# A change to a kernel

A Trainium2 kernel in Tile. Each change is traced through the code before it is run; then its result is given, and at the end why.

## The inputs

From the reference program:

~~~python
D_MODEL = 1024
BATCH = 1
SEQ = 512
DEPTH = 2
N_MIXERS = 2
RMS_EPS = 1e-6
GM_CHUNK = 128
GM_WIDTH = 2 * D_MODEL
GM_GROUPS = 8
GM_GROUP_DIM = GM_WIDTH // GM_GROUPS
RET_QK_DIM = 256
RET_HEADS = D_MODEL // RET_QK_DIM
RET_V_DIM = 2 * D_MODEL // RET_HEADS
RET_CHUNK = 128
ROPE_BASE = 10000.0
D_FF = 4 * D_MODEL
N_A = (DEPTH + 1) // 2
N_B = DEPTH // 2
kernel_name = "hybrid_gmlp_retention_trunk"
_drawn_inputs = setup_inputs
def setup_inputs(seed: int = 0) -> dict:
    key = jax.random.key(seed)
    ks = jax.random.split(key, 16)
    f32 = jnp.float32
    nrm = lambda k, shape, scale: jax.random.normal(k, shape, f32) * scale
    return {
        "x": nrm(ks[0], (BATCH, SEQ, D_MODEL), 1.0),
        "norm_mix_g": 1.0 + nrm(ks[1], (DEPTH, D_MODEL), 0.02),
        "norm_ffn_g": 1.0 + nrm(ks[2], (DEPTH, D_MODEL), 0.02),
        "a_w_in": nrm(ks[3], (N_A, D_MODEL, 2 * GM_WIDTH), D_MODEL ** -0.5),
        "a_b_in": nrm(ks[4], (N_A, 2 * GM_WIDTH), 0.02),
        "a_v_norm_g": 1.0 + nrm(ks[5], (N_A, GM_WIDTH), 0.02),
        "a_w_s": nrm(ks[6], (N_A, GM_GROUPS, GM_CHUNK, GM_CHUNK), GM_CHUNK ** -0.5),
        "a_b_s": 1.0 + nrm(ks[7], (N_A, GM_GROUPS, GM_CHUNK), 0.02),
        "a_w_out": nrm(ks[8], (N_A, GM_WIDTH, D_MODEL), GM_WIDTH ** -0.5),
        "b_w_in": nrm(ks[9], (N_B, D_MODEL, 2 * RET_HEADS * (RET_QK_DIM + RET_V_DIM)), D_MODEL ** -0.5),
        "b_head_norm_g": 1.0 + nrm(ks[10], (N_B, RET_HEADS * RET_V_DIM), 0.02),
        "b_w_out": nrm(ks[11], (N_B, RET_HEADS * RET_V_DIM, D_MODEL), (RET_HEADS * RET_V_DIM) ** -0.5),
        "mlp_w1": nrm(ks[12], (DEPTH, D_MODEL, D_FF), D_MODEL ** -0.5),
        "mlp_w2": nrm(ks[13], (DEPTH, D_FF, D_MODEL), D_FF ** -0.5),
        "final_norm_g": 1.0 + nrm(ks[14], (D_MODEL,), 0.02),
    }
def setup_inputs(seed=0):
    import zlib
    import numpy as np
    out = dict(_drawn_inputs(seed))
    spreads = {}
    factors = {'a_b_in': 2.947,
     'a_v_norm_g': 16.573,
     'a_b_s': 18.127,
     'b_head_norm_g': 147.601,
     'final_norm_g': 23.462,
     'norm_ffn_g': 4.578}
    for name, (base, spread) in spreads.items():
        noise = np.random.default_rng([zlib.crc32(name.encode()), seed]).standard_normal(out[name].shape)
        drawn = base * np.exp(spread * noise) if base else spread * noise
        out[name] = __import__('jax').numpy.asarray(drawn.astype(out[name].dtype))
    for name, factor in factors.items():
        out[name] = (out[name] * factor).astype(out[name].dtype)
    return out
~~~

## The kernel

This version passes the check below.

~~~python
from contextlib import ExitStack
import numpy as np
import concourse.bass as bass
import concourse.tile as tile
from concourse import bass_utils, mybir
from concourse.masks import make_identity
from concourse._compat import with_exitstack
F32 = mybir.dt.float32
F32R = mybir.dt.float32r
I32 = mybir.dt.int32
AF = mybir.ActivationFunctionType
ALU = mybir.AluOpType
PSUM = bass.MemoryType.PSUM
P = 128
T = 512
D = 1024
KD = D // P
NT = T // P
FF = 4096
GW = 2048
H = 4
DK = 256
DV = 512
EPS = 1e-6
GELU_C = 0.7978845608028654
GELU_K = 0.044715
class Raw:
    def __init__(self, src, parts=1):
        self.src, self.parts, self.tile, self.done = src, parts, None, 0
class Piece:
    def __init__(self, raw, view, shape):
        self.raw, self.view, self.shape = raw, view, shape
        self.hi = self.lo = None
def pieces_f(w, rows, cols):
    out = []
    for c in range(cols[0], cols[1], 256):
        raw = Raw(w[rows[0] : rows[1], c : c + 256].rearrange("(k p) n -> p k n", p=P))
        for i in range(2):
            out.append(Piece(raw, (slice(None), slice(None), slice(i * P, (i + 1) * P)), [P, 8, P]))
    return out
def pieces_t(w, rows, cols, parts=1):
    out = []
    for r in range(rows[0], rows[1], 512):
        raw = Raw(w[r : r + 512, cols[0] : cols[1]].rearrange("(k p) n -> p k n", p=P), parts)
        for i in range(2):
            out.append(Piece(raw, (slice(None), slice(2 * i, 2 * i + 2), slice(None)), [P, 2, 512]))
    return out
def pieces_o(w, rows, cols):
    out = []
    for c in range(cols[0], cols[1], 512):
        raw = Raw(w[rows[0] : rows[1], c : c + 512].rearrange("(k p) n -> p k n", p=P))
        for i in range(2):
            out.append(Piece(raw, (slice(None), slice(None), slice(i * 256, (i + 1) * 256)), [P, 4, 256]))
    return out
@with_exitstack
def trunk(ctx, tc, x, norm_mix_g, norm_ffn_g, a_w_in, a_b_in, a_v_norm_g, a_w_s, a_b_s, a_w_out,
          b_w_in, b_head_norm_g, b_w_out, mlp_w1, mlp_w2, final_norm_g, trig, decay, out):
    nc = tc.nc
    ctx.enter_context(tc.manual_schedule())
    keep = ctx.enter_context(tc.tile_pool(name="keep", bufs=1))
    wts = ctx.enter_context(tc.tile_pool(name="wts", bufs=3))
    bigp = ctx.enter_context(tc.tile_pool(name="bigp", bufs=10))
    work = ctx.enter_context(tc.tile_pool(name="work", bufs=2))
    psum = ctx.enter_context(tc.tile_pool(name="psum", bufs=6, space=PSUM))
    RAW_BUFS, LOOK = 2, 3
    def big(shape, dt, name):
        return bigp.tile(shape, dt, tag="big", name=name)
    def tmp(name, tag, bufs=2):
        return work.tile([P, T], F32, tag=tag, name=name, bufs=bufs)
    def zt(name):
        return tmp(name, "z", 4)
    def z2t(name):
        return tmp(name, "z2", 4)
    def acc(name):
        return psum.tile([P, 512], F32, tag="acc", name=name, bufs=6)
    def mis(name):
        return psum.tile([P, 512], F32, tag="mis", name=name, bufs=2)
    def f32(ap):
        return ap.bitcast(F32)
    xT = [keep.tile([P, T], F32, name=f"xT{k}") for k in range(KD)]
    hH = [keep.tile([P, T], F32R, name=f"hH{k}") for k in range(KD)]
    hL = [keep.tile([P, T], F32R, name=f"hL{k}") for k in range(KD)]
    ident = keep.tile([P, P], F32, name="ident")
    onesr = keep.tile([P, P], F32R, name="onesr")
    rows = keep.tile([P, P], F32, name="rows")
    gT = keep.tile([P, 80], F32, name="gT")
    wide = keep.tile([P, D], F32, name="wide")
    rbc, r2bc = wide[:, 0:T], wide[:, T:D]
    r4 = keep.tile([P, NT], F32, name="r4")
    rh4 = keep.tile([P, NT], F32, name="rh4")
    vgh = keep.tile([P, 16], F32, name="vgh")
    make_identity(nc, ident)
    nc.gpsimd.memset(rows, 1.0)
    vecs = [
        norm_mix_g.rearrange("l (k p) -> (l k) p", p=P),
        norm_ffn_g.rearrange("l (k p) -> (l k) p", p=P),
        a_v_norm_g.rearrange("l (k p) -> (l k) p", p=P),
        b_head_norm_g.rearrange("l (k p) -> (l k) p", p=P),
        a_b_in[0:1, 0:GW].rearrange("l (k p) -> (l k) p", p=P),
    ]
    rows2 = keep.tile([16, P], F32, name="rows2")
    nc.scalar.dma_start(out=rows2, in_=vecs[0])
    nc.scalar.copy(out=onesr, in_=rows)
    MIX, FFN, VG, HG, BU = 0, 16, 32, 48, 64
    order, steps, raws, pending = [], [], [], []
    pos = {"raw": 0, "piece": 0, "low": 0, "done": 0}
    def load_part(r):
        if r.tile is None:
            r.tile = wts.tile([P] + list(r.src.shape[1:]), F32, tag="raw", name=f"raw{raws.index(r)}", bufs=RAW_BUFS)
        s = r.src.shape[1] // r.parts
        i = r.done
        nc.sync.dma_start(out=r.tile[:, i * s : (i + 1) * s, :], in_=r.src[:, i * s : (i + 1) * s, :])
        r.done += 1
    def load_raws(upto):
        while pos["raw"] < min(upto, len(raws)):
            r = raws[pos["raw"]]
            while r.done < r.parts:
                load_part(r)
            pos["raw"] += 1
    def prep_tiles(i):
        p = order[i]
        p.hi = wts.tile(p.shape, F32R, tag="wH", name=f"wH{i}", bufs=4)
        p.lo = wts.tile(p.shape, F32R, tag="wL", name=f"wL{i}", bufs=3)
    def prep(upto, low=None):
        low = upto if low is None else low
        while pos["piece"] < min(upto, len(order)):
            p = order[pos["piece"]]
            load_raws(raws.index(p.raw) + RAW_BUFS)
            prep_tiles(pos["piece"])
            nc.scalar.copy(out=p.hi, in_=p.raw.tile[p.view])
            pos["piece"] += 1
        while pos["low"] < min(low, len(order)):
            p = order[pos["low"]]
            nc.vector.tensor_sub(out=p.lo, in0=p.raw.tile[p.view], in1=f32(p.hi))
            pos["low"] += 1
    def launch(g):
        if next(g, "end") != "end":
            pending.append(g)
    def advance():
        for g in list(pending):
            if next(g, "end") == "end":
                pending.remove(g)
    def flush():
        while pending:
            advance()
    def refill():
        n = pos["done"]
        prep(n + (LOOK if n >= 4 else 1), n + (LOOK - 1 if n >= 4 else 1))
    def step(fn, *ps):
        for p in ps:
            order.append(p)
            if p.raw not in raws:
                raws.append(p.raw)
        steps.append((fn, ps))
    def do(fn):
        step(lambda: fn())
    def mm3(ps, ah, al, bh, bl, start, stop):
        nc.tensor.matmul(ps, lhsT=ah, rhs=bh, start=start, stop=False)
        nc.tensor.matmul(ps, lhsT=ah, rhs=bl, start=False, stop=False)
        nc.tensor.matmul(ps, lhsT=al, rhs=bh, start=False, stop=stop)
    state = {}
    def norm_chunk(k, gcol):
        norm_split(k, gcol)
        squares(k, gcol)
    def norm_split(k, gcol):
        g = gT[:, gcol + k : gcol + k + 1]
        nc.vector.tensor_scalar_mul(hH[k], xT[k], g)
        nc.vector.scalar_tensor_tensor(out=hL[k], in0=xT[k], scalar=g, in1=f32(hH[k]), op0=ALU.mult, op1=ALU.subtract)
    def squares(k, gcol):
        if k == 0:
            state["ssq"] = tmp(f"ssq{gcol}", "ssq", 1)
            nc.scalar.activation(state["ssq"], xT[k], AF.Square)
        else:
            sq = tmp(f"sq{gcol}_{k}", "sq")
            nc.scalar.activation(sq, xT[k], AF.Square)
            nc.gpsimd.tensor_tensor(out=state["ssq"], in0=state["ssq"], in1=sq, op=ALU.add)
    def rsqrt(dst, a, n, name):
        y, t = [work.tile([P, n], F32, tag=f"rs{i}_{n}", name=f"{name}_{i}", bufs=2) for i in range(2)]
        nc.vector.tensor_scalar(out=t.bitcast(I32), in0=a.bitcast(I32), scalar1=1, scalar2=None, op0=ALU.logical_shift_right)
        nc.vector.tensor_scalar(out=y.bitcast(I32), in0=t.bitcast(I32), scalar1=-1.0, scalar2=float(0x5F3759DF - (1 << 31)), op0=ALU.mult, op1=ALU.add)
        for i in range(3):
            nc.vector.tensor_mul(t, y, y)
            nc.vector.scalar_tensor_tensor(out=t, in0=t, scalar=0.5, in1=a, op0=ALU.mult, op1=ALU.mult)
            nc.vector.scalar_tensor_tensor(out=dst if i == 2 else y, in0=t, scalar=1.5, in1=y, op0=ALU.subtract, op1=ALU.mult)
    def over_tokens(v):
        return v.unsqueeze(2).broadcast_to([P, NT, P])
    def by_token(v):
        return v.rearrange("p (n j) -> p n j", j=P)
    diag_mask = ident.unsqueeze(1).broadcast_to([P, NT, P])
    def split(src, name, low=nc.vector):
        tag = "uz" if src.shape[1] == T else "small"
        hi, lo = [work.tile(list(src.shape), F32R, tag=tag, name=f"{name}_{i}", bufs=2) for i in range(2)]
        nc.scalar.copy(out=hi, in_=src)
        low.tensor_tensor(out=lo, in0=src, in1=f32(hi), op=ALU.subtract)
        return hi, lo
    def stats(ssq, dst, scale, name):
        hi, lo = split(ssq, f"st_{name}", nc.gpsimd)
        yield
        ps = mis(f"st_{name}")
        nc.tensor.matmul(ps, lhsT=onesr, rhs=hi, start=True, stop=False)
        nc.tensor.matmul(ps, lhsT=onesr, rhs=lo, start=False, stop=True)
        own = tmp(f"own_{name}", "uz")
        a = work.tile([P, NT], F32, tag="ms", name=f"ms_{name}", bufs=2)
        nc.vector.tensor_tensor(out=by_token(own), in0=by_token(ps), in1=diag_mask, op=ALU.mult)
        nc.vector.tensor_reduce(out=a, in_=by_token(own), op=ALU.add, axis=mybir.AxisListType.X)
        nc.vector.tensor_scalar(out=a, in0=a, scalar1=scale, scalar2=EPS, op0=ALU.mult, op1=ALU.add)
        rsqrt(dst, a, NT, f"rs_{name}")
        yield
    def spread(src, dst, name):
        d = []
        for part in split(src, f"sp_{name}"):
            dg = work.tile([P, T], F32R, tag="uz", name=f"dg{len(d)}_{name}", bufs=2)
            nc.vector.tensor_tensor(out=by_token(dg), in0=diag_mask, in1=over_tokens(f32(part)), op=ALU.mult)
            d.append(dg)
        yield
        ps = mis(f"bc_{name}")
        nc.tensor.matmul(ps, lhsT=onesr, rhs=d[0], start=True, stop=False)
        nc.tensor.matmul(ps, lhsT=onesr, rhs=d[1], start=False, stop=True)
        nc.scalar.copy(out=dst, in_=ps)
    def norm(name, wide=True, square=False):
        yield from stats(state["ssq"], r4, 1.0 / D, name)
        if wide:
            yield from spread(r4, rbc, name)
            if square:
                nc.scalar.activation(r2bc, rbc, AF.Square)
    def mm_f(p, ps, bH, bL, ks, last):
        for k in ks:
            mm3(ps, p.hi[:, k, :], p.lo[:, k, :], bH[k], bL[k], k == 0, k == last)
    def mm_o(p, t, ps, bH, bL):
        ts = slice(t * P, (t + 1) * P)
        for k in range(4):
            mm3(ps, p.hi[:, k, ts], p.lo[:, k, ts], bH[:, k, :], bL[:, k, :], k == 0, k == 3)
    def feat(p, bufs, evac, name, behind=None):
        def run(p):
            ps = acc(name)
            mm_f(p, ps, *bufs(), range(8), 7)
            advance()
            refill()
            if behind:
                behind()
            launch(evac(ps))
        step(run, p)
    def feat_late(p, q, evacs, name):
        def run(p, q):
            pa, pb = acc(f"{name}a"), acc(f"{name}b")
            flush()
            for r, ps in ((p, pa), (q, pb)):
                mm_f(r, ps, hH, hL, range(7), 7)
            for r, ps in ((p, pa), (q, pb)):
                mm_f(r, ps, hH, hL, [7], 7)
            advance()
            refill()
            launch(evacs[0](pa))
            launch(evacs[1](pb))
        step(run, p, q)
    def tokens(plist, bufs, evac, name, behind=None, last=None):
        accs = {}
        behind = behind or {}
        def one(i):
            def run(p):
                if i == 0:
                    for n in range(NT):
                        accs[n] = acc(f"{name}_{n}")
                aH, aL = bufs()
                for n in range(NT):
                    s = slice(n * P, (n + 1) * P)
                    for k in range(2):
                        kk = 2 * i + k
                        mm3(accs[n], aH[kk][:, s], aL[kk][:, s], p.hi[:, k, :], p.lo[:, k, :], kk == 0, kk == 7)
                advance()
                refill()
                if i in behind:
                    behind[i]()
                if i == 3:
                    for n in range(NT):
                        launch(evac(n, accs[n]))
            return run
        for i, p in enumerate(plist[:2] if last else plist):
            step(one(i), p)
        if last:
            step(lambda *ps: last(bufs, accs, evac, *ps), *plist[2:])
    def hs():
        return hH, hL
    win = a_w_in[0]
    v_raw, gu, yH, yL, bx = {}, {}, {}, {}, {}
    ssqv = keep.tile([P, NT, 4], F32, name="ssqv")
    rs4 = keep.tile([P, NT], F32, name="rs4")
    xr2 = [big([P, 2, NT, 256], F32, f"xr{b}") for b in range(2)]
    xb = x.rearrange("o (n p) d -> p (o n) d", p=P)
    def load_x(b, h=None):
        s = slice(0, 256) if h is None else slice(h * P, (h + 1) * P)
        nc.sync.dma_start(out=xr2[b // 2][:, b % 2, :, s], in_=xb[:, :, b * 256 + s.start : b * 256 + s.stop])
    def load_a():
        bx["v"] = big([P, GW], F32, "bvb")
        nc.sync.dma_start(out=bx["v"], in_=a_b_in[0, GW : 2 * GW].partition_broadcast(P))
        bx["ws"] = big([P, 2, 8, P], F32, "ws")
        nc.sync.dma_start(out=bx["ws"][:, 0], in_=a_w_s[0].rearrange("g t s -> t g s"))
    def columns(src, lo, hi):
        n = hi - lo
        ps = mis(f"g_t{lo}")
        nc.tensor.transpose(ps[:, 0:n], src[0:n, :], ident[0:n, 0:n])
        nc.vector.tensor_copy(gT[:, lo:hi], ps[:, 0:n])
    def x_chunk(k, first=None):
        ps = (mis, acc)[k // 2 % 2](f"xt{k}")
        for n in range(NT):
            nc.tensor.transpose(ps[:, n * P : (n + 1) * P], xr2[k // 4][:, k // 2 % 2, n, (k % 2) * P : (k % 2 + 1) * P], ident)
        if first:
            g = gT[:, MIX + k : MIX + k + 1]
            first[0]()
            nc.vector.tensor_scalar_mul(hH[k], ps, g)
            first[1]()
            nc.vector.scalar_tensor_tensor(out=hL[k], in0=ps, scalar=g, in1=f32(hH[k]), op0=ALU.mult, op1=ALU.subtract)
            nc.scalar.copy(out=xT[k], in_=ps)
        else:
            nc.scalar.copy(out=xT[k], in_=ps)
            norm_split(k, MIX)
    def ws_prep():
        w = bx["ws"]
        for i in range(2):
            ps = mis(f"wst{i}")
            for g in range(4):
                nc.tensor.transpose(ps[:, g * P : (g + 1) * P], w[:, 0, 4 * i + g, :], ident)
            nc.scalar.copy(out=w[:, 1, 4 * i : 4 * i + 4, :], in_=ps.rearrange("p (g t) -> p g t", t=P))
        nc.gpsimd.affine_select(out=w[:, 1], in_=w[:, 1], pattern=[[0, 8], [1, P]], compare_op=ALU.is_ge, fill=0.0, base=0, channel_multiplier=-1)
        bsh = bx["bs"] = w[:, 0]
        nc.sync.dma_start(out=bsh, in_=a_b_s[0].partition_broadcast(P))
        nc.gpsimd.tensor_scalar(out=bsh, in0=bsh, scalar1=0.5, scalar2=None, op0=ALU.mult)
        nc.gpsimd.tensor_scalar(out=vgh, in0=gT[:, VG : VG + 16], scalar1=0.5, scalar2=None, op0=ALU.mult)
    def gelu2(dst, z, z2):
        nc.vector.scalar_tensor_tensor(out=z2, in0=z2, scalar=1.0 / GELU_K, in1=z, op0=ALU.add, op1=ALU.mult)
        nc.scalar.activation(z2, z2, AF.Tanh, scale=GELU_C * GELU_K)
        yield
        nc.vector.scalar_tensor_tensor(out=dst, in0=z2, scalar=1.0, in1=z, op0=ALU.add, op1=ALU.mult)
    def evac_v(j):
        def ev(n, ps):
            if n == 0:
                v_raw[j] = big([P, NT, 512], F32, f"v{j}")
            z, z2 = zt(f"vz{j}_{n}"), z2t(f"vs{j}_{n}")
            nc.vector.scalar_tensor_tensor(out=z, in0=ps, scalar=r4[:, n : n + 1], in1=bx["v"][:, j * 512 : (j + 1) * 512], op0=ALU.mult, op1=ALU.add)
            nc.scalar.activation(z2, z, AF.Square)
            yield
            yield from gelu2(v_raw[j][:, n, :], z, z2)
            nc.scalar.activation(z2, v_raw[j][:, n, :], AF.Square, accum_out=ssqv[:, n, j : j + 1])
        return ev
    def v_stats():
        s = work.tile([P, NT], F32, tag="ms", name="ssv", bufs=2)
        a = work.tile([P, NT], F32, tag="ms2", name="msv", bufs=1)
        nc.vector.tensor_reduce(out=s, in_=ssqv, op=ALU.add, axis=mybir.AxisListType.X)
        nc.vector.tensor_scalar(out=a, in0=s, scalar1=0.25 / GW, scalar2=EPS, op0=ALU.mult, op1=ALU.add)
        rsqrt(rs4, a, NT, "rs_v")
        nc.vector.tensor_scalar_mul(rs4, rs4, 0.5)
        v_scale(0)
    def v_scale(j):
        for n in range(NT):
            v = v_raw[j][:, n, :]
            nc.scalar.activation(v, v, AF.Copy, scale=rs4[:, n : n + 1])
    def evac_u(f):
        def ev(ps):
            j, c = f // 4, f % 4
            if c == 0:
                gu[j] = big([P, 4, T], F32, f"gu{j}")
            z, z2 = zt(f"uz{f}"), z2t(f"us{f}")
            nc.vector.tensor_mul(z, ps, rbc)
            nc.scalar.activation(z, z, AF.Identity, bias=gT[:, BU + f : BU + f + 1])
            nc.scalar.activation(z2, z, AF.Square)
            yield
            yield from gelu2(gu[j][:, c, :], z, z2)
        return ev
    def gate(f):
        j, c, g = f // 4, f % 4, f // 2
        ps = mis(f"sg{f}")
        for n in range(NT):
            nc.tensor.matmul(ps[:, n * P : (n + 1) * P], lhsT=v_raw[j][:, n, c * P : (c + 1) * P], rhs=bx["ws"][:, 1, g, :], start=True, stop=True)
        def gen():
            if c == 0:
                yH[j] = big([P, 4, T], F32R, f"yH{j}")
                yL[j] = big([P, 4, T], F32R, f"yL{j}")
            s = zt(f"sg{f}")
            nc.vector.scalar_tensor_tensor(
                out=s.rearrange("p (n t) -> p n t", t=P),
                in0=ps.rearrange("p (n t) -> p n t", t=P),
                scalar=vgh[:, f : f + 1],
                in1=bx["bs"][:, g : g + 1, :].broadcast_to([P, NT, P]),
                op0=ALU.mult,
                op1=ALU.add,
            )
            nc.gpsimd.tensor_tensor(out=s, in0=s, in1=gu[j][:, c, :], op=ALU.mult)
            yield
            nc.scalar.copy(out=yH[j][:, c, :], in_=s)
            yield
            nc.vector.tensor_sub(out=yL[j][:, c, :], in0=s, in1=f32(yH[j][:, c, :]))
        launch(gen())
    def evac_x(gcol=None, scaled=False):
        def ev(i, ps):
            if scaled:
                t = tmp(f"xs{i}", "uz")
                nc.vector.tensor_mul(t, ps, r2bc)
                nc.vector.tensor_add(xT[i], xT[i], t)
            else:
                nc.vector.tensor_add(xT[i], xT[i], ps)
            if gcol is not None:
                norm_chunk(i, gcol)
        return ev
    def out_piece(p, i, h, name, gcol=None, before=None, behind=None):
        ev = evac_x(gcol)
        def run(p):
            if before:
                before()
            for t in range(2):
                ps = acc(f"{name}{h}_{i}{t}")
                mm_o(p, t, ps, yH[h], yL[h])
                if t == 1:
                    advance()
                    refill()
                    if behind:
                        behind()
                ev(2 * i + t, ps)
        step(run, p)
    def nxt(g, times=1):
        return lambda: [next(g, None) for _ in range(times)]
    nrm = norm("mix0")
    vl = [pieces_t(win, (0, D), (GW + 512 * j, GW + 512 * (j + 1)), parts=4 if j == 0 else 1) for j in range(4)]
    accs0 = {}
    def two_chunks(i):
        prep(i + 2)
        for k in (2 * i + 2, 2 * i + 3):
            x_chunk(k)
        for k in (2 * i, 2 * i + 1):
            squares(k, MIX)
    def v0(i):
        def run(p):
            if i == 0:
                for n in range(NT):
                    accs0[n] = acc(f"v0_{n}")
            if i in (1, 2):
                two_chunks(i)
            for k in range(2):
                kk = 2 * i + k
                if i == 0 and k == 1:
                    two_chunks(0)
                if i == 3:
                    prep(5 + k)
                    if k == 0:
                        squares(6, MIX)
                        squares(7, MIX)
                    next(nrm)
                wh, wl = p.hi[:, k, :], p.lo[:, k, :]
                for j, (h, w) in enumerate(((hH, wh), (hH, wl), (hL, wh))):
                    for n in range(NT):
                        nc.tensor.matmul(accs0[n], lhsT=h[kk][:, n * P : (n + 1) * P], rhs=w, start=kk == 0 and j == 0, stop=kk == 7 and j == 2)
                if i == 2 and k == 0:
                    columns(rows, 16, 80)
            if i == 3:
                for n in range(NT):
                    launch(evac_v(0)(n, accs0[n]))
                next(nrm)
        return run
    for i, p in enumerate(vl[0]):
        step(v0(i), p)
    tokens(vl[1], hs, evac_v(1), "v1", {1: nxt(nrm)})
    tokens(vl[2], hs, evac_v(2), "v2", {1: ws_prep})
    tokens(vl[3], hs, evac_v(3), "v3")
    ul = [pieces_f(win, (0, D), (512 * j, 512 * (j + 1))) for j in range(4)]
    ol = [pieces_o(a_w_out[0], (512 * j, 512 * (j + 1)), (0, D)) for j in range(4)]
    def U(j, i, f=None):
        feat(ul[j][i], hs, evac_u(4 * j + i), f"u{j}_{i}", (lambda: gate(f)) if f is not None else None)
    def O(j, i, f=None):
        out_piece(ol[j][i], i, j, "o", FFN if j == 3 else None, behind=(lambda: gate(f)) if f is not None else None)
    do(advance)
    U(0, 0)
    do(v_stats)
    U(0, 1)
    U(0, 2)
    U(0, 3)
    for i in range(4):
        U(1, i, i)
        if i == 1:
            do(lambda: v_scale(1))
    U(2, 0, 4)
    U(2, 1)
    do(lambda: v_scale(2))
    for i in range(4):
        O(0, i)
    U(2, 2, 5)
    U(2, 3, 6)
    U(3, 0, 7)
    U(3, 1)
    do(advance)
    for i in range(4):
        O(1, i, 8 + i)
        if i == 2:
            do(lambda: v_scale(3))
    U(3, 2)
    U(3, 3, 12)
    for i in range(4):
        O(2, i, 13 + i if i < 3 else None)
    do(flush)
    for i in range(4):
        O(3, i)
    aH, aL = {}, {}
    def evac_a(q, i):
        def ev(ps):
            b = 2 * q + i // 4
            if i % 4 == 0:
                aH[b] = big([P, 4, T], F32R, f"aH{q}_{i}")
                aL[b] = big([P, 4, T], F32R, f"aL{q}_{i}")
            h, l = aH[b][:, i % 4, :], aL[b][:, i % 4, :]
            r, s = zt(f"r{i}"), z2t(f"rr{i}")
            nc.scalar.activation(r, ps, AF.Relu)
            nc.scalar.activation(s, r, AF.Square)
            nc.vector.tensor_mul(h, r, r)
            yield
            nc.vector.tensor_sub(out=l, in0=s, in1=f32(h))
        return ev
    def acts(q):
        def get():
            return tuple([d[j][:, c, :] for j in (2 * q, 2 * q + 1) for c in range(4)] for d in (aH, aL))
        return get
    def up(l, q, behind=None, late=False):
        pl = pieces_f(mlp_w1[l], (0, D), (1024 * q, 1024 * (q + 1)))
        behind = behind or {}
        i = 0
        if late:
            feat_late(pl[0], pl[1], (evac_a(q, 0), evac_a(q, 1)), f"up{l}{q}")
            i = 2
        while i < 8:
            feat(pl[i], hs, evac_a(q, i), f"up{l}{q}_{i}", behind.get(i))
            i += 1
    def down(l, q, gcol=None):
        pl = pieces_f(mlp_w2[l], (1024 * q, 1024 * (q + 1)), (0, D))
        ev = evac_x(gcol, True)
        do(flush)
        for i in range(8):
            def evac(ps, i=i):
                ev(i, ps)
                return iter(())
            feat(pl[i], acts(q), evac, f"dn{l}{q}_{i}")
    nrm_f0 = norm("ffn0", square=True)
    up(0, 0, {2: nxt(nrm_f0), 3: nxt(nrm_f0, 2), 5: nxt(nrm_f0)}, late=True)
    up(0, 1)
    down(0, 0)
    up(0, 2)
    down(0, 1)
    up(0, 3)
    down(0, 2)
    down(0, 3, gcol=MIX + 8)
    bw = b_w_in[0]
    QW, KW, VW, GWT = 0, H * DK, 2 * H * DK, 2 * H * DK + H * DV
    nrm1 = norm("mix1")
    tab, qk, vv, pp, oo, gt = {}, {}, {}, {}, {}, {}
    POFF = [0, 512, 896, 1152]
    def load_b():
        tab["t"] = big([P, 4, T], F32, "trg")
        nc.sync.dma_start(out=tab["t"][:, 0:2, :], in_=trig)
        tab["d"] = big([P, H, T], F32, "dec")
        nc.sync.dma_start(out=tab["d"], in_=decay)
    def trig_scaled():
        for i in range(2):
            nc.vector.tensor_mul(tab["t"][:, 2 + i, :], tab["t"][:, i, :], rbc)
    def rope(h, which, pa, pb):
        cos, sin = tab["t"][:, 2, :], tab["t"][:, 3, :]
        if which == 0:
            qk[h] = (big([P, 4, T], F32R, f"qkH{h}"), big([P, 4, T], F32R, f"qkL{h}"))
        m = [zt(f"m{h}{which}{i}") for i in range(4)]
        nc.vector.tensor_mul(m[0], pa, cos)
        nc.vector.tensor_mul(m[3], pa, sin)
        nc.vector.tensor_mul(m[1], pb, sin)
        nc.vector.tensor_mul(m[2], pb, cos)
        nc.gpsimd.tensor_tensor(out=m[0], in0=m[0], in1=m[1], op=ALU.subtract)
        nc.gpsimd.tensor_tensor(out=m[2], in0=m[2], in1=m[3], op=ALU.add)
        yield
        for i, mm in ((0, m[0]), (1, m[2])):
            hi, lo = qk[h][0][:, 2 * which + i, :], qk[h][1][:, 2 * which + i, :]
            nc.scalar.copy(out=hi, in_=mm)
            nc.vector.tensor_sub(out=lo, in0=mm, in1=f32(hi))
    def qk_unit(h, behind=None):
        behind = behind or {}
        for which in range(2):
            c0 = (QW, KW)[which] + h * DK
            pl = pieces_f(bw, (0, D), (c0, c0 + DK))
            got = []
            def evac(ps, which=which, got=got):
                got.append(ps)
                return rope(h, which, *got) if len(got) == 2 else iter(())
            for i in range(2):
                feat(pl[i], hs, evac, f"qk{h}{which}{i}", behind.get(2 * which + i))
    def evac_vv(h):
        def ev(n, ps):
            if n == 0:
                vv[h] = (big([P, NT, DV], F32R, f"vvH{h}"), big([P, NT, DV], F32R, f"vvL{h}"))
            hi, lo = vv[h][0][:, n, :], vv[h][1][:, n, :]
            nc.scalar.activation(hi, ps, AF.Copy, scale=r4[:, n : n + 1])
            nc.vector.scalar_tensor_tensor(out=lo, in0=ps, scalar=r4[:, n : n + 1], in1=f32(hi), op0=ALU.mult, op1=ALU.subtract)
            return iter(())
        return ev
    def scores(h, j):
        if j == 0:
            pp[h] = (big([P, 1280], F32R, f"pH{h}"), big([P, 1280], F32R, f"pL{h}"))
        qh, ql = qk[h]
        n = T - j * P
        ps = mis(f"sc{h}{j}")
        js, iss = slice(j * P, (j + 1) * P), slice(j * P, T)
        for d in range(2):
            mm3(ps[:, :n], qh[:, 2 + d, js], ql[:, 2 + d, js], qh[:, d, iss], ql[:, d, iss], d == 0, d == 1)
        def gen():
            pm = tmp(f"pm{h}{j}", "sq")
            hi, lo = pp[h][0][:, POFF[j] : POFF[j] + n], pp[h][1][:, POFF[j] : POFF[j] + n]
            nc.vector.tensor_mul(pm[:, :n], ps[:, :n], tab["d"][:, h, :n])
            nc.scalar.copy(out=hi, in_=pm[:, :n])
            yield
            nc.vector.tensor_sub(out=lo, in0=pm[:, :n], in1=f32(hi))
        launch(gen())
    def av(h, c):
        if c == 0:
            oo[h] = big([P, 4, T], F32, f"o{h}")
        vhi, vlo = vv[h]
        ph, pl = pp[h]
        ps = mis(f"av{h}{c}")
        cs = slice(c * P, (c + 1) * P)
        for j in range(NT):
            s = slice(POFF[j], POFF[j] + T - j * P)
            mm3(ps[:, j * P :], vhi[:, j, cs], vlo[:, j, cs], ph[:, s], pl[:, s], j == 0, j == NT - 1)
        def gen():
            o = oo[h][:, c, :]
            if c == 0:
                state["ssqh"] = tmp(f"ssqh{h}", "ssq", 1)
                nc.scalar.activation(state["ssqh"], ps, AF.Square)
            else:
                sq = tmp(f"sqh{h}{c}", "sq")
                nc.scalar.activation(sq, ps, AF.Square)
                nc.gpsimd.tensor_tensor(out=state["ssqh"], in0=state["ssqh"], in1=sq, op=ALU.add)
            nc.scalar.activation(o, ps, AF.Copy, scale=gT[:, HG + 4 * h + c : HG + 4 * h + c + 1])
            yield
            yield
            nc.vector.tensor_mul(o, o, gt[h][:, c, :])
        launch(gen())
    def head_norm(h):
        yield from stats(state["ssqh"], rh4, 1.0 / DV, f"h{h}")
        yield from spread(rh4, r2bc, f"h{h}")
    def make_y(h, cs):
        if 0 in cs:
            yH[h] = big([P, 4, T], F32R, f"ryH{h}")
            yL[h] = big([P, 4, T], F32R, f"ryL{h}")
        def gen():
            for c in cs:
                nc.vector.tensor_mul(oo[h][:, c, :], oo[h][:, c, :], r2bc)
                nc.scalar.copy(out=yH[h][:, c, :], in_=oo[h][:, c, :])
            for c in cs:
                nc.vector.tensor_sub(out=yL[h][:, c, :], in0=oo[h][:, c, :], in1=f32(yH[h][:, c, :]))
            return
            yield
        launch(gen())
    def evac_g(h, c):
        def ev(ps):
            if c == 0:
                gt[h] = big([P, 4, T], F32, f"gt{h}")
            z, s = zt(f"gz{h}{c}"), z2t(f"gs{h}{c}")
            nc.vector.tensor_mul(z, ps, rbc)
            nc.scalar.activation(s, z, AF.Sigmoid)
            yield
            nc.vector.tensor_mul(gt[h][:, c, :], z, s)
        return ev
    def v_unit(h, behind=None):
        tokens(pieces_t(bw, (0, D), (VW + h * DV, VW + (h + 1) * DV)), hs, evac_vv(h), f"vv{h}", behind)
    def g_unit(h, behind):
        pl = pieces_f(bw, (0, D), (GWT + h * DV, GWT + (h + 1) * DV))
        for i in range(4):
            feat(pl[i], hs, evac_g(h, i), f"g{h}_{i}", behind.get(i))
    def o_unit(h, gcol=None, behind=None):
        behind = behind or {}
        pl = pieces_o(b_w_out[0], (h * DV, (h + 1) * DV), (0, D))
        for i in range(4):
            out_piece(pl[i], i, h, "ro", gcol, behind=behind.get(i))
    def each(fn, h):
        return {i: (lambda i=i: fn(h, i)) for i in range(4)}
    def finish_head(h):
        g = head_norm(h)
        return {0: nxt(g, 3), 1: nxt(g), 2: lambda: make_y(h, (0, 1)), 3: lambda: make_y(h, (2, 3))}
    v_unit(0, {0: nxt(nrm1), 1: nxt(nrm1, 2), 3: nxt(nrm1)})
    do(trig_scaled)
    qk_unit(0)
    g_unit(0, each(scores, 0))
    qk_unit(1, each(av, 0))
    hn0, sc1 = head_norm(0), each(scores, 1)
    fin = {0: nxt(hn0), 1: nxt(hn0, 2), 2: lambda: (next(hn0, None), make_y(0, (0, 1))), 3: lambda: make_y(0, (2, 3))}
    v_unit(1, {i: (lambda i=i: (sc1[i](), fin[i]())) for i in range(4)})
    g_unit(1, each(av, 1))
    o_unit(0, behind=finish_head(1))
    for h in (2, 3):
        qk_unit(h)
        v_unit(h, each(scores, h))
        g_unit(h, each(av, h))
        o_unit(h - 1, behind=finish_head(h))
    o_unit(H - 1, gcol=FFN + 8)
    xtok = [None, None]
    r2 = keep.tile([P, NT], F32, name="r2")
    ssf = keep.tile([P, NT, 2], F32, name="ssf")
    ms0 = keep.tile([P, NT], F32, name="ms0")
    def to_tokens(c, n):
        if n == 0:
            xtok[c] = big([P, NT, 512], F32, f"xtok{c}")
        ps = mis(f"tt{c}{n}")
        for k in range(4):
            nc.tensor.transpose(ps[:, k * P : (k + 1) * P], xT[4 * c + k][:, n * P : (n + 1) * P], ident)
        nc.scalar.copy(out=xtok[c][:, n, :], in_=ps)
    nrm_f1 = norm("ffn1", wide=False)
    def s2():
        next(nrm_f1, None)
        nc.vector.tensor_mul(r2, r4, r4)
    def evac_last(q, c):
        def ev(n, ps):
            xv = xtok[c][:, n, :]
            nc.vector.scalar_tensor_tensor(out=xv, in0=ps, scalar=r2[:, n : n + 1], in1=xv, op0=ALU.mult, op1=ALU.add)
            if q == 3:
                nc.scalar.activation(tmp(f"fsq{c}{n}", "sq"), xv, AF.Square, accum_out=ssf[:, n, c : c + 1])
                if c == 0:
                    nc.vector.tensor_scalar(out=ms0[:, n : n + 1], in0=ssf[:, n, 0:1], scalar1=1.0 / D, scalar2=EPS, op0=ALU.mult, op1=ALU.add)
                nc.gpsimd.tensor_tensor(out=xv, in0=xv, in1=wide[:, 512 * c : 512 * (c + 1)], op=ALU.mult)
            return iter(())
        return ev
    def finish(n):
        a = [work.tile([P, 1], F32, tag=f"fa{i}", name=f"fa{i}_{n}", bufs=2) for i in range(3)]
        t, y = [work.tile([P, 1], F32, tag=f"fy{i}", name=f"fy{i}_{n}", bufs=2) for i in range(2)]
        nc.vector.scalar_tensor_tensor(out=a[0], in0=ssf[:, n, 1:2], scalar=1.0 / D, in1=ms0[:, n : n + 1], op0=ALU.mult, op1=ALU.add)
        yield
        nc.vector.tensor_scalar(out=t.bitcast(I32), in0=a[0].bitcast(I32), scalar1=1, scalar2=None, op0=ALU.logical_shift_right)
        nc.vector.tensor_scalar_mul(a[1], a[0], 0.25)
        nc.vector.tensor_scalar_mul(a[2], a[0], 0.0625)
        yield
        nc.vector.tensor_scalar(out=y.bitcast(I32), in0=t.bitcast(I32), scalar1=-1.0, scalar2=float(0x5F3759DF - (1 << 31)), op0=ALU.mult, op1=ALU.add)
        yield
        for i in range(3):
            nc.vector.scalar_tensor_tensor(out=t, in0=y, scalar=a[i], in1=y, op0=ALU.mult, op1=ALU.mult)
            yield
            nc.vector.scalar_tensor_tensor(out=y, in0=t, scalar=3.0, in1=y, op0=ALU.subtract, op1=ALU.mult)
            yield
        o = [zt(f"out0{n}"), z2t(f"out1{n}")]
        nc.scalar.activation(o[0], xtok[0][:, n, :], AF.Copy, scale=y)
        nc.sync.dma_start(out=out[0, n * P : (n + 1) * P, 0:512], in_=o[0])
        nc.vector.tensor_scalar_mul(o[1], xtok[1][:, n, :], y)
        nc.sync.dma_start(out=out[0, n * P : (n + 1) * P, 512:1024], in_=o[1])
    def ends(bufs, accs, evac, *ps):
        aH, aL = bufs()
        fins = []
        def go(steps):
            for _ in range(steps):
                for g in list(fins):
                    if next(g, "end") == "end":
                        fins.remove(g)
        for n in range(NT):
            s = slice(n * P, (n + 1) * P)
            for i, p in enumerate(ps):
                for k in range(2):
                    kk = 4 + 2 * i + k
                    mm3(accs[n], aH[kk][:, s], aL[kk][:, s], p.hi[:, k, :], p.lo[:, k, :], False, kk == 7)
            launch(evac(n, accs[n]))
            go(5)
            fins.append(finish(n))
            go(4 if n < 2 else 0)
        go(16)
    def down_t(q):
        do(flush)
        for c in range(2):
            tokens(pieces_t(mlp_w2[1], (1024 * q, 1024 * (q + 1)), (512 * c, 512 * (c + 1))), acts(q), evac_last(q, c), f"dt{q}{c}",
                   last=ends if q == 3 and c == 1 else None)
    tt = {2: [(0, 0), (0, 1)], 3: [(0, 2)], 4: [(0, 3)], 5: [(1, 0)], 6: [(1, 1)], 7: [(1, 2), (1, 3)]}
    up(1, 0, {i: (lambda v=v, i=i: ([to_tokens(*a) for a in v], next(nrm_f1) if i == 2 else s2() if i == 3 else None)) for i, v in tt.items()}, late=True)
    def load_gain():
        nc.sync.dma_start(out=wide, in_=final_norm_g.partition_broadcast(P))
        nc.vector.tensor_scalar_mul(wide, wide, 0.125)
    do(load_gain)
    up(1, 1)
    down_t(0)
    up(1, 2)
    down_t(1)
    up(1, 3)
    down_t(2)
    down_t(3)
    for h in range(2):
        load_x(0, h)
        load_part(raws[0])
    load_x(1)
    load_part(raws[0])
    load_part(raws[0])
    load_x(2)
    load_raws(2)
    load_x(3)
    for i in range(1, 5):
        nc.sync.dma_start(out=rows[(i - 1) * 16 : i * 16, :], in_=vecs[i])
    load_a()
    warm = mis("warm")
    for _ in range(5):
        nc.tensor.matmul(warm[:, 0:P], lhsT=ident, rhs=ident, start=True, stop=True)
    columns(rows2, 0, 16)
    prep_tiles(0)
    for k in range(2):
        p = order[0]
        x_chunk(k, [lambda: nc.scalar.copy(out=p.hi[:, k, :], in_=p.raw.tile[:, k, :]),
                    lambda: nc.vector.tensor_sub(out=p.lo[:, k, :], in0=p.raw.tile[:, k, :], in1=f32(p.hi[:, k, :]))])
    pos["piece"] = pos["low"] = 1
    loaded_b = False
    for fn, ps in steps:
        pos["done"] += len(ps)
        fn(*ps)
        refill()
        if pos["done"] >= 100 and not loaded_b:
            load_b()
            loaded_b = True
    flush()
_INS = ["x", "norm_mix_g", "norm_ffn_g", "a_w_in", "a_b_in", "a_v_norm_g", "a_w_s", "a_b_s", "a_w_out",
        "b_w_in", "b_head_norm_g", "b_w_out", "mlp_w1", "mlp_w2", "final_norm_g"]
_OUTS = [((1, T, D), "float32")]
def _tables():
    f = np.float32
    lin = np.arange(DK // 2, dtype=f) * f(1.0 / (DK // 2 - 1))
    lin[-1] = 1.0
    inv = f(1.0) / np.power(10000.0, lin.astype(np.float64)).astype(f)
    ang = (np.arange(T, dtype=f)[:, None] * inv[None, :]).astype(np.float64)
    trig = np.stack([np.cos(ang).T, np.sin(ang).T], axis=1).astype(f)
    lg = np.log((f(1.0) - f(2.0) ** (f(-5.0) - np.arange(H, dtype=f))).astype(f)).astype(np.float64)
    diff = np.arange(T)[None, :] - np.arange(P)[:, None]
    dec = np.where(diff[None] >= 0, np.exp(lg[:, None, None] * np.maximum(diff, 0)[None]), 0.0)
    dec = (dec * DK**-0.5).astype(f).transpose(1, 0, 2)
    return np.ascontiguousarray(trig), np.ascontiguousarray(dec)
def kernel(**inputs):
    import concourse.bacc as _bacc
    import concourse.tile as _tile
    from concourse.bass_utils import run_bass_kernel_spmd as _run
    nc = _bacc.Bacc("TRN2", target_bir_lowering=False, num_devices=1)
    arrays, args = {}, []
    trig, dec = _tables()
    given = [(n, inputs[n]) for n in _INS] + [("trig", trig), ("decay", dec)]
    for name, a in given:
        a = np.ascontiguousarray(a)
        arrays[f"in_{name}_dram"] = a
        args.append(nc.dram_tensor(f"in_{name}_dram", a.shape, mybir.dt.from_np(a.dtype), kind="ExternalInput").ap())
    for i, (shape, dtype) in enumerate(_OUTS):
        dt = mybir.dt.from_np(np.dtype(dtype))
        args.append(nc.dram_tensor(f"out_{i}_dram", shape, dt, kind="ExternalOutput").ap())
    with _tile.TileContext(nc) as tc:
        trunk(tc, *args)
    r = _run(nc, [arrays], core_ids=[0])
    got = tuple(r.results[0][f"out_{i}_dram"] for i in range(len(_OUTS)))
    return got[0]
~~~

## The check

Each version is built for the chip and then run in the instruction-level simulator with its race detector on. The run must end, and the outputs must be finite and agree with the reference within bounds. A version can fail by a data race, a semaphore race, a deadlock, NaN or inf, wrong values, a read of memory that it has not written, or a refusal by the build. The simulator fills memory that was never written with NaN and refuses most reads of bytes that still belong to an earlier tile. Tile gives a tile its slot at its first write; tiles of one tag take their slots in the order in which the code first writes them, while other ready work may be reordered; a deadlock over slots is found when the kernel is built.

## Change 1, to the kernel above

~~~diff
--- before.py
+++ after.py
@@ -59,7 +59,7 @@
     ctx.enter_context(tc.manual_schedule())
     keep = ctx.enter_context(tc.tile_pool(name="keep", bufs=1))
     wts = ctx.enter_context(tc.tile_pool(name="wts", bufs=3))
-    bigp = ctx.enter_context(tc.tile_pool(name="bigp", bufs=10))
+    bigp = ctx.enter_context(tc.tile_pool(name="bigp", bufs=9))
     work = ctx.enter_context(tc.tile_pool(name="work", bufs=2))
     psum = ctx.enter_context(tc.tile_pool(name="psum", bufs=6, space=PSUM))
     RAW_BUFS, LOOK = 2, 3
~~~

### Trace

1. The diff has one hunk. `bigp` goes from `bufs=10` to `bufs=9`. Every `big(...)` tile uses tag "big" in SBUF. No shape, index, PSUM bank or other tag changes. The pool shrinks, so no space sum is needed.

2. Which tiles hold "big" slots at the start? `xr0`, `xr1`, `bvb` and `ws` are loaded first. The `xr` tiles end with `x_chunk(6)` and `x_chunk(7)`, run by `two_chunks(2)` in v0 trip 2. v0 is first written after that, in `gelu2`. After all four evacuations the live tiles are ws, v0, v1, v2, v3, which is 5. `bvb` is last read in the first part of `evac_v(3)`. This part closes.

3. First gates. `evac_u(0)` writes gu0 on the advance in `U(0, 1)`: 6 live. `U(1,0,0)` runs gate(0), whose generator writes `yH` after one yield and `yL` after two.
   - Advance in U(1,1): yH0 and gu1 are written. Live: ws, v0-v3, gu0, gu1, yH0 = 8.
   - Advance in U(1,2): yL0 is written = 9.
   - gate(3), in U(1,3), makes the last matmul reading v0 and the last gpsimd read of gu0. That leaves ws, v1, v2, v3, gu1, yH0, yL0 = 7.
   Nine slots just suffice here.

4. Middle trip. `U(2, 0, 4)` runs gate(4), which names yH1 and yL1 but writes neither yet, then launches `evac_u(8)`. On the advance in `U(2, 1)`, yH1[0] is written by `nc.scalar.copy(out=yH[j][:, c, :], in_=s)` and gu2[0] by `gelu2`. Live: ws, v1, v2, v3, gu1, gu2, yH0, yL0, yH1 = 9. The pool is full.

5. Does something die before the next new tile? The next steps are `do(lambda: v_scale(2))`, which rewrites v2 in place, and O(0,0). O(0,0) runs `mm_o` for t=0 and t=1, then `advance()`. That resumes gate(4)'s generator at `nc.vector.tensor_sub(out=yL[j][:, c, :], ...)`, the first write of yL1, needing a tenth slot. Checking each holder:
   - ws: read by all later gates.
   - v1 and gu1: read by gates 5, 6 and 7 in U(2,2), U(2,3), U(3,0).
   - v2 and gu2: gates 8-11.
   - v3: gates 12-15.
   - yH0 and yL0: read by O(0,1), O(0,2), O(0,3), still to come.
   - yH1: read by O(1,*).
   None of the nine is finished.

6. Could the wait be satisfied by later work? The earliest releases are yH0/yL0, after O(0,3)'s matmuls. The trunk is under `tc.manual_schedule()`, so the written order is taken as engine order. The Vector queue is strict FIFO by the Trainium skill's PSUM page. Behind the yL1 write stand the refill's `nc.vector.tensor_sub(out=p.lo, ...)` and the `nc.vector.tensor_add(xT[i], xT[i], ps)` of O(0,0). Refill in O(0,0) converts low halves only two pieces ahead, so O(0,3) needs low halves produced by Vector instructions after the blocked one. PE cannot finish O(0,3), Vector cannot pass yL1, and yL1 waits on O(0,3): a cycle.

7. Would reordering escape it? If the builder could move that one subtraction later, O(0,*) could complete and free two slots. The printed `manual_schedule` speaks against such movement, though its code is not printed.

8. Other places. MLP: two quarters of aH/aL are 8 tiles. `load_b` fires at done=100, inside down(0,2), with q=2 and q=3 live: 8 + trg + dec = 10. The dec DMA would wait on the sync queue, but `load_raws` already covers pieces up to 105, past this unit's last piece 103, so that wait ends with down(0,2).

9. Retention. During qk_unit(1, each(av, 0)), on the advance at which=1, i=0, rope writes qkH1 and qkL1. Live: trg, dec, vvH0, vvL0, pH0, pL0, gt0, o0, qkH1, qkL1 = 10. vv0 and pp0 are released only by av(0,3), two feat steps later. That step's weights need Vector low halves issued behind the blocked `tensor_sub`. The same cycle appears a second time.

10. Forecast: no bytes are misaddressed, since slots are guarded by releases, so races and wrong values are not expected. The first failure is the yL1 allocation in O(0,0), a certain cycle in written order, with the qk1 allocation behind it. The build should report a slot deadlock.

Verdict before the run: it deadlocks (chance of passing: 4 in 100).

### Result

The version deadlocked.

~~~text
DeadlockException: Deadlock detected!
Tile raw16_1447 (needed by I-1448, InstDMACopy from kernel.py::112) is waiting for a slot of tag 'raw' of pool 'wts' (bufs=2); all of that tag's slots are held by raw14_1269, raw15_1368.
Tile gu2_1332 (needed by I-1411, InstTensorScalarPtr from kernel.py::333) is waiting for a slot of tag 'big' of pool 'bigp' (bufs=9); all of that tag's slots are held by gu1_1134, v1_566, v2_735, v3_888, ws_140, yH0_1129, yH1_1327, yL0_1130, yL1_1328.
If the tiles on a line above must be live at the same time, raise bufs= for their tag or give some of them another tag.
  line 840, in kernel: with _tile.TileContext(nc) as tc:
~~~

## Trying a fix

Step 5 puts the cycle in `O(0,0)`, but the message names `gu2_1332`, not yL1. `evac_u(8)`, launched in `U(2, 0, 4)`, yields twice before writing gu2, so both gate(4)'s yL1 and gu2 arrive on the advance in `O(0,0)`. yL1 takes the ninth slot; gu2 is the tenth. yH0 and yL0 are needed through O(0,3), whose low weights stand behind gu2 on Vector; the wait for raw16 in 'wts' follows. `bufs=9` set this off. A repair can lower the peak: gate(4) can start in O(0,3). The same excess occurs elsewhere. In `qk_unit(1, ...)`, qkH1/qkL1 make ten before av(0,3). In `g_unit(h, ...)` for h = 1 and 2, y(h-1), vv, p, o and gt plus trg and dec make ten. In `up(1, 1)`, eight aH/aL tiles join two xtok tiles.

~~~diff
--- before.py
+++ after.py
@@ -477,9 +477,9 @@
         if i == 1:
             do(lambda: v_scale(1))
-    U(2, 0, 4)
+    U(2, 0)
     U(2, 1)
     do(lambda: v_scale(2))
     for i in range(4):
-        O(0, i)
+        O(0, i, 4 if i == 3 else None)
     U(2, 2, 5)
     U(2, 3, 6)
@@ -631,6 +631,6 @@
                 nc.gpsimd.tensor_tensor(out=state["ssqh"], in0=state["ssqh"], in1=sq, op=ALU.add)
             nc.scalar.activation(o, ps, AF.Copy, scale=gT[:, HG + 4 * h + c : HG + 4 * h + c + 1])
-            yield
-            yield
+            for _ in range(2 + c):
+                yield
             nc.vector.tensor_mul(o, o, gt[h][:, c, :])
         launch(gen())
@@ -674,4 +674,6 @@
     def each(fn, h):
         return {i: (lambda i=i: fn(h, i)) for i in range(4)}
+    def avs(h):
+        return {0: lambda: [av(h, c) for c in range(4)]}
     def finish_head(h):
         g = head_norm(h)
@@ -681,14 +683,14 @@
     qk_unit(0)
     g_unit(0, each(scores, 0))
-    qk_unit(1, each(av, 0))
+    qk_unit(1, avs(0))
     hn0, sc1 = head_norm(0), each(scores, 1)
     fin = {0: nxt(hn0), 1: nxt(hn0, 2), 2: lambda: (next(hn0, None), make_y(0, (0, 1))), 3: lambda: make_y(0, (2, 3))}
     v_unit(1, {i: (lambda i=i: (sc1[i](), fin[i]())) for i in range(4)})
-    g_unit(1, each(av, 1))
+    g_unit(1, avs(1))
     o_unit(0, behind=finish_head(1))
     for h in (2, 3):
         qk_unit(h)
         v_unit(h, each(scores, h))
-        g_unit(h, each(av, h))
+        g_unit(h, avs(h))
         o_unit(h - 1, behind=finish_head(h))
     o_unit(H - 1, gcol=FFN + 8)
@@ -770,10 +772,10 @@
         nc.vector.tensor_scalar_mul(wide, wide, 0.125)
     do(load_gain)
+    down_t(0)
     up(1, 1)
-    down_t(0)
+    down_t(1)
     up(1, 2)
-    down_t(1)
+    down_t(2)
     up(1, 3)
-    down_t(2)
     down_t(3)
     for h in range(2):
@@ -804,5 +806,5 @@
         fn(*ps)
         refill()
-        if pos["done"] >= 100 and not loaded_b:
+        if pos["done"] >= 104 and not loaded_b:
             load_b()
             loaded_b = True
~~~

gu2 becomes the eighth live tile, and yH1 follows O(0,3). All four `av` calls end vv and p before gt or qk1 is written; `range(2 + c)` keeps each gt read at its old advance. Alternating `up` and `down_t` leaves six live there, and `load_b` starts after `down(0, 2)`. The recounted peak is nine. Risks are a missed tenth tile, a generator reading gt too early, and four `av` calls over two mis slots, which Scalar frees in order. Chance of passing: 85 in 100.

The patched version passed the check.

The run confirms that the patched order needs no tenth slot and stays within the bounds; it was not run on a chip. It cures the fault with `bufs=9` kept. It gives up the overlap of layer 1's `up(1, q + 1)` with the wait for quarter q's last evacuations before `down_t(q)`, and launches `load_b` later. No run tested the `av`, `up` or `load_b` hunks alone, so their need is not proven.

## Why change 1 failed

When all slots of a tag are held, a first write gets one only when the last use of some holder ends; if every holder's last use needs work queued behind the write, none ends. The rule comes from Tile's slot handling and the strict FIFO of Vector in the Trainium skill's PSUM page; that the written order holds rests on `manual_schedule`. Before the change the tenth slot let Vector pass on, so the O(0,*) matmuls could end yH0 and yL0.

On a chip. The build stops while the instructions are being ordered, so no program exists and nothing reaches a chip.

The trace in hindsight. The forecast of a slot deadlock was right. Steps 5 and 6 decided it: ten tiles needed at O(0,0), and a release behind the blocked Vector work. They named the wrong waiting tile.

Step 3, "writes gu0 on the advance in `U(0, 1)`": it is `U(0, 2)`; gu1 comes in U(1,2), so U(1,1) has 7 live, not 8.
Step 4, "gu2[0] by `gelu2`" in `U(2, 1)`: 8 are live there.
Steps 5 and 10 have yL1 need the tenth slot: yL1 is ninth, gu2 tenth.
Step 9, "two feat steps later": one, and its low halves were issued at the refill two steps before it. The claimed second cycle does not follow, and no run tested it alone.

The trace left out more places with ten tiles, `g_unit(h, ...)` for h = 1 and 2 and `up(1, q)` for q from 1, which the patched version reorders.

Step 7 rested on unprinted `manual_schedule`; the result settles that doubt.

To carry over. When a pool loses a slot under a manual schedule, place each tile's first write by counting its generator's yields. At the peak, check whether every holder's last use needs work queued behind the waiting write; one that does not will free its slot.
